# A change to a kernel

A Trainium2 kernel in raw Bass. Each change is traced through the code before it is run; then its result is given, and at the end why.

## The inputs

From the reference program:

~~~python
D_MODEL = 1024
BATCH = 1
SEQ = 256
DEPTH = 2
GRID_W = 64
N_Q_HEADS = 8
N_KV_HEADS = 2
HEAD_DIM = 64
Q_BLOCK = 128
ROPE_THETA = 10000.0
ATTN_WIDTH = N_Q_HEADS * HEAD_DIM
KV_WIDTH = N_KV_HEADS * HEAD_DIM
SGU_GROUPS = 8
SGU_WIDTH = 512
SGU_GROUP_DIM = SGU_WIDTH // SGU_GROUPS
SGU_CHUNK = 128
Q_END = ATTN_WIDTH
K_END = Q_END + KV_WIDTH
V_END = K_END + KV_WIDTH
Z_END = V_END + 2 * SGU_WIDTH
GA_END = Z_END + D_MODEL
IN_COLS = GA_END + D_MODEL
N_EXPERTS = 64
TOP_K = 8
N_GROUPS = 8
TOPK_GROUPS = 4
EXPERT_FF = 256
SHARED_FF = 256
ROUTED_SCALE = 2.5
MOE_BLOCK = 128
ALPHA = (2 * DEPTH) ** 0.25
BETA = (8 * DEPTH) ** -0.25
CTX_LEN = 256
N_MIXERS = 2
N_ATT = (DEPTH + 1) // 2
N_RWKV = DEPTH // 2
ATT_Q_HEADS = D_MODEL // HEAD_DIM
ATT_KV_HEADS = ATT_Q_HEADS // 4
ATT_GROUP = ATT_Q_HEADS // ATT_KV_HEADS
WINDOW = 128
BLOCK = 128
ROPE_BASE = 10000.0
RWKV_HEADS = D_MODEL // HEAD_DIM
DECAY_LORA = 64
ICLR_LORA = 64
GATE_LORA = 128
D_FF = 4 * D_MODEL
def setup_inputs(seed=0):
    out = dict(first_inputs(seed))
    for name, value in second_inputs(seed + 1).items():
        if name != "x":
            out[name + "_2"] = value
    return out
def setup_inputs(seed=0):
    import zlib
    import numpy as np
    out = dict(_drawn_inputs(seed))
    spreads = {}
    factors = {'q_scale': 8.0,
     'k_scale': 8.0,
     'sgu_ln_g': 8.0,
     'sgu_ln_b': 8.0,
     'b_spatial': 8.0,
     'w_branch_a': 2.785,
     'att_q_gain_2': 8.0,
     'att_k_gain_2': 8.0,
     'att_sink_2': 8.0,
     'rwkv_w1_2': 5.009,
     'rwkv_w2_2': 4.826,
     'rwkv_gn_g_2': 2.769,
     'rwkv_gn_b_2': 28.036}
    for name, (base, spread) in spreads.items():
        noise = np.random.default_rng([zlib.crc32(name.encode()), seed]).standard_normal(out[name].shape)
        drawn = base * np.exp(spread * noise) if base else spread * noise
        out[name] = jnp.asarray(drawn.astype(out[name].dtype))
    for name, factor in factors.items():
        out[name] = (out[name] * factor).astype(out[name].dtype)
    return out
~~~

## The kernel

This version passes the check below. Parts that the changes do not touch are left out, as marked.

~~~python
# ... lines 1 to 5 stand in the diff
from concourse import mybir
from concourse.alu_op_type import AluOpType as ALU
ACT = mybir.ActivationFunctionType
F32 = mybir.dt.float32
F32R = mybir.dt.float32r
AX = mybir.AxisListType.X
ALPHA = 4.0 ** 0.25
NRING = 5
NEXTRA = 7
# ... lines 15 to 20 stand in the diff
    def __init__(self):
        self.known, self.counting = {}, True
    def __getitem__(self, key):
        return self.known.get(key, (None, 1)) if self.counting else self.known[key]
    def last(self, *keys):
        return max((self[k] for k in keys), key=lambda x: x[1])
class Signal:
    def __init__(self, sem, at):
        self.sem, self.at, self.n = sem, at, 0
    def __call__(self, key=None, by=1):
        self.n += by
        if key is not None:
            if self.at.counting:
                self.at.known[key] = self.sem, self.n
            assert self.at.known[key] == (self.sem, self.n), key
        return self.sem, by
    def now(self):
        return self.sem, self.n
class Banks:
    def __init__(self, tiles):
        self.tiles, self.of = tiles, {}
        self.restart()
    def restart(self):
        self.freed, self.turn, self.among = [() for _ in self.tiles], 0, range(8)
# ... lines 45 to 48 left out
    def hold(self, i, key, *freed):
        old, self.freed[i], self.of[key] = self.freed[i], freed, self.tiles[i]
        return self.tiles[i], old
class Slots:
    def __init__(self, tiles, places, landed):
        self.places, self.tiles, self.landed, self.of, self.at = places, tiles, landed, {}, {}
# ... lines 55 to 60 left out
        old, self.used[i], self.of[key], self.at[key] = self.used[i], used, self.tiles[i], self.places[i]
        return i, self.tiles[i], old
class Rehearsal:
    def same(self, *args, **kwargs):
# ... lines 65 to 70 left out
    tensor_tensor_scan = affine_select = dma_start = then_inc = wait_ge = sem_inc = value_load = If = Else = same
class ScalarSteps:
    def __init__(self, e, done):
        self.e, self.done = e, done
    def act(self, out, in_, func, key=None, bias=0.0, scale=1.0, accum=None):
        more = {} if accum is None else {"accum_out": accum}
        self.e.wait_ge(*self.done.now())
        self.e.activation(out, in_, func, bias=bias, scale=scale, **more).then_inc(*self.done(key))
    def cp(self, out, in_, key=None):
        self.act(out, in_, ACT.Copy, key)
    def fma(self, out, in_, scale, bias, key=None):
        self.act(out, in_, ACT.Identity, key, bias=bias, scale=scale)
class VectorSteps:
    def __init__(self, e, done):
        self.e, self.done = e, done
    def tt(self, out, a, b, op, key=None):
        self.e.wait_ge(*self.done.now())
        self.e.tensor_tensor(out, a, b, op).then_inc(*self.done(key))
    def stt(self, out, a, s, b, op0, op1, key=None):
        self.e.wait_ge(*self.done.now())
        self.e.scalar_tensor_tensor(out, a, s, b, op0, op1).then_inc(*self.done(key))
    def ts(self, out, a, s1, s2, op0, op1, key=None):
        more = (s1, None, op0) if op1 is None else (s1, s2, op0, op1)
        self.e.wait_ge(*self.done.now())
        self.e.tensor_scalar(out, a, *more).then_inc(*self.done(key))
    def fma(self, out, in_, scale, bias, key=None):
        self.ts(out, in_, scale, bias, ALU.mult, ALU.add, key)
    def red(self, out, a, op, key=None):
        self.e.wait_ge(*self.done.now())
        self.e.tensor_reduce(out, a, AX, op).then_inc(*self.done(key))
    def rcp(self, out, a, key=None):
        self.e.wait_ge(*self.done.now())
        self.e.reciprocal(out, a).then_inc(*self.done(key))
    def cp(self, out, a, key=None):
        self.e.wait_ge(*self.done.now())
        self.e.tensor_copy(out, a).then_inc(*self.done(key))
    def ms(self, out, value, key=None):
        self.e.wait_ge(*self.done.now())
        self.e.memset(out, value).then_inc(*self.done(key))
    def top8(self, out, a, key=None):
        self.e.wait_ge(*self.done.now())
        self.e.max(out, a).then_inc(*self.done(key))
    def drop8(self, out, vals, a, imm, key=None):
        self.e.wait_ge(*self.done.now())
        self.e.match_replace(out, vals, a, imm).then_inc(*self.done(key))
    def bns(self, out, a, key=None):
        self.e.wait_ge(*self.done.now())
        self.e.bn_stats(out, a).then_inc(*self.done(key))
    def bna(self, out, a, key=None):
        self.e.wait_ge(*self.done.now())
        self.e.bn_aggr(out, a).then_inc(*self.done(key))
    def scan(self, out, a, b, key=None):
        self.e.wait_ge(*self.done.now())
        self.e.tensor_tensor_scan(out, a, b, 0.0, ALU.mult, ALU.add).then_inc(*self.done(key))
def bc(a, dim, n):
    dims = [list(d) for d in a.ap]
    dims.insert(dim, [0, n])
    return bass.AP(a.tensor, a.offset, dims)
def f32(a):
    return a.bitcast(F32)
def group(pe, out, pairs, start=True, stop=True):
    ins = None
    for i, (a, b) in enumerate(pairs):
        ins = pe.matmul(out, a, b, start=start and i == 0, stop=stop and i == len(pairs) - 1)
    return ins
def program(nc, D, out):
    ctx = ExitStack()
    with ctx:
        def sb(name, n):
            return ctx.enter_context(nc.sbuf_tensor(name, [128, n], F32))
        at = Values()
        signals, reached = [], {}
        def signal(name):
            signals.append(Signal(ctx.enter_context(nc.semaphore(name)), at))
            return signals[-1]
        with nc.sbuf_tensor("rounded", [128, NROUND], F32R) as rounded:
# ... lines 147 to 149 left out
        ident = sb("ident", 128)
        ones = sb("ones", 128)
# ... lines 152 to 159 left out
        stage = sb("stage", 2 * 256)
        small = sb("small", 512)
# ... lines 162 to 168 stand in the diff
        over_dve = signal("dve_over")
        made = signal("pe_made")
        acted = signal("act_did")
        formed = signal("dve_did")
        filled = signal("pool_did")
# ... lines 174 to 180 stand in the diff
        VO = D["voff"]
        rw, rb, ltri, tri = (routing[:, i:j] for i, j in ((0, 512), (512, 576), (576, 640), (640, 832)))
# ... lines 183 to 191 left out
        def carve(o, *sizes, end=ARENA):
            parts = []
            for n in sizes:
                parts.append(arena[:, o:o + n])
                o += n
            assert o <= end, o
            return parts
        def load(sp, key, used, src, parts=None, also=()):
            i, tile, old = weights.take(key, [used, *also])
            for use in old:
                sp.wait_ge(*at[use])
            if i >= NRING + NAPART and weights.fresh is not None:
                ended(sp, weights.fresh, "pe", "act", "dve")
                weights.fresh = None
            dst = tile[:, 0:src.shape[1]] if parts is None else tile.rearrange("p (a b) -> p a b", a=parts)
            sp.dma_start(dst, src).then_inc(*weights.landed[i](key, 16))
        def freed(pe, old):
            for key in old:
                reach(pe, *at[key])
        def reach(pe, sem, n):
            if reached.get(sem, 0) < n:
                pe.wait_ge(sem, n)
                reached[sem] = n
# ... lines 215 to 236 left out
        def pe_pump(pe):
# ... lines 238 to 247 left out
            def closes(n, blk, l, v, q):
                st = stage[:, n % 2 * 256:n % 2 * 256 + 256]
# ... lines 250 to 258 left out
                ins.then_inc(*made(("ada turned", n)))
            return Pump(opens, closes)
        def dve_pump(dve):
            do = VectorSteps(dve, formed)
            def opens(n, blk, l, v, q):
                if n > 1:
                    dve.wait_ge(*at["ada turned", n - 2])
                dve.wait_ge(*at["ada rows", n])
                do.cp(stage[:, n % 2 * 256:n % 2 * 256 + 256], psum.of["ada rows", n][:, 0:256], ("ada stage", n))
            def closes(n, blk, l, v, q):
                b = psum.of["ada turned", n]
                dve.wait_ge(*at["ada turned", n])
                if blk == 0 and v in (2, 5):
                    dst = gate[v // 3][:, q * 256:q * 256 + 256]
                    dve.wait_ge(*at["gate bias", l, v])
# ... lines 274 to 296 left out
        def turned_pe(pe, l, which, ready):
            xk = XS[:, :].rearrange("p (t d k) -> p t k d", t=2, k=8)
            for k2 in range(4):
                _, old = psum.take(("turned", l, which, k2), ("turned out", l, which, 2 * k2 + 1))
                freed(pe, old)
            for t in range(2):
                reach(pe, *at[ready(t)])
                for k2 in range(4):
# ... lines 305 to 307 left out
                    if t:
                        ins.then_inc(*made(("turned", l, which, k2)))
        def turned_out(eng, do, mine, dst, l, which):
            o = l * 32 + which * 16
            for k in range(8):
                if k // 2 % 2 != mine:
                    continue
                if k % 2 == 0:
                    eng.wait_ge(*at["turned", l, which, k // 2])
                do.fma(dst[:, k * 256:k * 256 + 256], psum.of["turned", l, which, k // 2][:, k % 2 * 256:k % 2 * 256 + 256],
                       mod1[:, o + 8 + k:o + 9 + k], mod1[:, o + k:o + k + 1], ("turned out", l, which, k))
        def turned_done(eng, l, which):
            eng.wait_ge(*at["turned out", l, which, 5])
            eng.wait_ge(*at["turned out", l, which, 7])
# ... lines 322 to 354 left out
        def rope_act(act, do, key, nt, nh):
            ss = small[:, 64:64 + nt * nh].rearrange("p (t h) -> p t h", t=nt)
            act.wait_ge(*at["rms sum", key])
            do.act(ss, ss, ACT.Sqrt, ("rms root", key), bias=eps6[:, 0:1], scale=1.0 / 64)
        class Heads:
# ... lines 360 to 371 left out
            def order(self):
# ... lines 373 to 398 left out
            def buffer(self, h, g):
                n = sum(self.spans[:h]) + g
                places = [(hh, gg) for hh in range(self.n) for gg in range(self.spans[hh])]
                return n % 2, places[n - 2] if n > 1 else None
        def attend_pe(pe, pump, H):
            name = H.name
            psum.among = range(6)
            for what, h, g in H.order():
# ... lines 407 to 429 left out
                elif what == "values":
                    if h % 8 == 0 and g == 0:
                        for t in range(2):
                            _, old = psum.hold(6 + t, (name, "o", h // 8, t), (name, "o out", h // 8, t))
# ... lines 434 to 470 left out
        def attend_dve(dve, pump, H):
            do, name = VectorSteps(dve, formed), H.name
            for what, h, g in H.order():
# ... lines 474 to 491 left out
                elif what == "group":
# ... lines 493 to 497 left out
                    by = H.sums[:, all_].rearrange("p (a t) -> p a t", t=2)
# ... lines 499 to 523 left out
        def end(name, which, done):
# ... lines 525 to 546 left out
        M = MixerMemory()
# ... lines 548 to 584 left out
        def mixer_pe(pe, pump, l):
# ... lines 586 to 608 left out
            for a in range(3):
                b, old = psum.take(("qkT", l, a), ("qkT out", l, a))
                freed(pe, old)
                for s in range(2):
                    for t in range(2):
                        if a < 2:
                            src = M.q4[:, t, 4 * a + 2 * s:4 * a + 2 * s + 2, :].rearrange("p h d -> p (h d)")
                        else:
                            src = M.TM[:, t * 256 + s * 128:t * 256 + s * 128 + 128]
# ... lines 618 to 695 left out
        def mixer_dve(dve, pump, l):
# ... lines 697 to 767 left out
                ln_rest(dve, do, ("mixer", l), M.Z, M.lg, M.lb, XS[:, :], t)
            end(("mixer", l), "dve", formed)
# ... lines 770 to 778 stand in the diff
                                                 (6400, 6656), (6656, 7168), (7168, 7680)))
                self.SelA, self.ST = (sa0, sa1), (st0, st1)
                self.ws = self.gt[:, 200:201], self.gt[:, 201:202]
                self.HP, self.HTT = self.HX[:, 0:256], self.HX[:, 256:512]
                self.hv = self.hT.rearrange("p (k t) -> p k t", k=8)
# ... lines 784 to 789 stand in the diff
            chosen = eng.value_load(flags[0:1, l * 32 + p:l * 32 + p + 1], min_val=0, max_val=1)
            n, before, always = done.n, list(psum.freed), dict(reached)
# ... lines 792 to 803 left out
        def gate_up(l, e):
            low, apart, _ = halves_at(l, e)
# ... lines 806 to 809 left out
        def over_half(l, e, t, name):
            o = 256 * halves_at(l, e)[2][name]
            return psum.of["over gu", l, e, t][:, o:o + 256]
# ... lines 813 to 827 stand in the diff
            for name, parts in (("ws_gate", None), ("ws_up", None), ("ws_down", 2)):
# ... lines 829 to 843 stand in the diff
            pump.until(0, l, 3, 4)
            turned_pe(pe, l, 1, lambda t: ("ln", ("mixer", l), t))
# ... lines 846 to 853 left out
            shared = [weights.of[name, l] for name in ("ws_gate", "ws_up", "ws_down")]
# ... lines 855 to 857 left out
            for j in range(2):
                b, old = psum.hold(j, ("shared gu", l, j), ("shared h", l, j))
                freed(pe, old)
# ... lines 861 to 881 stand in the diff
                                            E.HX[:, 512 + j * 256 + t * 128:512 + j * 256 + t * 128 + 128],
                                            wv[:, j, nh * 512:nh * 512 + 512], start=first and j == 0, stop=last and j == 1)
                return ins
            def gather(Q, k, i):
# ... lines 886 to 888 left out
                for kk in range(2):
                    ins = group(pe, b[:, kk * 256:kk * 256 + 256],
                                [(x_.rearrange("p (t k d) -> p t k d", t=2, k=8)[:, t, k + kk, :],
# ... lines 892 to 906 stand in the diff
                    for j in range(2):
                        ins = pe.transpose(b[:, j * 128:j * 128 + 128], E.HP[:, j * 128:j * 128 + 128], ident[:, :])
                else:
                    _, old = psum.hold(1, ("st", l, 0), ("st out", l, 0))
                    freed(pe, old)
                if new is not None:
                    reach(pe, *at["chosen", l, new // 2])
                    for t in range(2):
                        c = t * 256 + new % 2 * 128
# ... lines 916 to 932 stand in the diff
                        for k in (5, 7):
                            reach(pe, *at["xe out", l, new // 2, k])
# ... lines 935 to 949 stand in the diff
                    hidden(1, "w_up").then_inc(*made(("up", l, new)))
                for nh in range(2):
                    if p >= 0:
                        reach(pe, *at["yl", l, p, nh])
# ... lines 954 to 965 stand in the diff
                            freed(pe, old)
                        b, old = psum.hold(3, ("over turned", l, e), ("over hw", l, e))
# ... lines 968 to 971 left out
                        with pe.If(full):
                            for t in range(2):
                                group(pe, psum.of["over gu", l, e, t].rearrange("p (a f) -> p a f", a=2),
                                      [(E.hv[:, k, t * 128:t * 128 + 128], gu(k)) for k in range(8)]) \
                                    .then_inc(*over_pe(("over gu", l, e, t)))
                            for t in range(2):
                                pe.wait_ge(*at["over h", l, e, t])
                                for j in range(2):
                                    ins = pe.transpose(b[:, j * 256 + t * 128:j * 256 + t * 128 + 128],
                                                       E.HA[:, 512 + t * 256 + j * 128:640 + t * 256 + j * 128], ident[:, :])
# ... lines 982 to 988 stand in the diff
                            pe.sem_inc(over_pe.sem, 3)
                            pe.wait_ge(*at["over hw", l, e])
                            pe.sem_inc(over_pe.sem, 1)
                if new is not None:
                    if new == 0:
                        reach(pe, *at["flags", l])
                    over(pe, over_pe, l, new, block)
# ... lines 996 to 1002 stand in the diff
        def moe_act(act, l):
# ... lines 1004 to 1008 left out
            do.act(E.sc, psum.of["scores", l][:, 0:128], ACT.Sigmoid, ("scores out", l))
# ... lines 1010 to 1015 stand in the diff
                do.fma(E.XE[Q % 2][:, k * 256:k * 256 + 256],
                       psum.of["xe", l, Q, k - k % 2][:, k % 2 * 256:k % 2 * 256 + 256],
# ... lines 1018 to 1020 left out
            for p, new, Q, ks, n in rounds(l):
                if p >= 0:
                    act.wait_ge(*at["st out", l, p])
                    for nh in range(2):
                        act.wait_ge(*at["yd", l, p, nh])
                        if p:
                            act.wait_ge(*at["added", l, p - 1, nh])
                        do.act(E.YH[:, nh * 512:nh * 512 + 512], psum.of["yd", l, p, nh][:, :], ACT.Copy,
                               ("yh", l, p, nh), scale=E.ws[p % 2])
                if new is not None:
                    act.wait_ge(*at["up", l, new])
                    do.act(E.HA[:, 0:256], psum.of["gu", l, new][:, 0:256], ACT.Silu, ("ha", l, new))
                for k in ks[0:2]:
# ... lines 1034 to 1040 stand in the diff
                if new is not None:
                    if new == 0:
                        act.wait_ge(*at["flags", l])
# ... lines 1044 to 1046 left out
        def moe_dve(dve, pump, l):
# ... lines 1048 to 1053 left out
            sc, sl, mk, gt, gm, gs, Gt, sid = E.sc, E.sl, E.mk, E.gt, E.gm, E.gs, E.Gt, E.sid
# ... lines 1055 to 1061 left out
            for t in range(2):
# ... lines 1063 to 1066 left out
                e64 = slice(t * 64, t * 64 + 64)
# ... lines 1068 to 1074 left out
                st = sl[:, e64].rearrange("p (g c) -> p g c", g=8)
# ... lines 1076 to 1079 left out
                do.drop8(gs[:, e64], gt[:, 160:168], mk[:, e64], -3.3e38)
                do.tt(mk[:, e64], mk[:, e64], gs[:, e64], ALU.not_equal)
# ... lines 1082 to 1117 stand in the diff
                       psum.of["xe", l, Q, k - k % 2][:, k % 2 * 256:k % 2 * 256 + 256],
                       mod1[:, o + 8 + k:o + 9 + k], mod1[:, o + k:o + k + 1], ("xe out", l, Q, k))
            dve.wait_ge(*at["tri"])
# ... lines 1121 to 1124 left out
            for p, new, Q, ks, n in rounds(l):
                if p >= 0:
                    dve.wait_ge(*at["turned back", l, p])
                    do.cp(E.HTT, psum.tiles[p % 2][:, 0:256], ("htt", l, p))
                if new is not None:
                    b1 = psum.tiles[p % 2]
                    dve.wait_ge(*at["turned back", l, p])
                    do.red(E.ws[new % 2], b1[:, 256:512], ALU.add)
                    do.ts(E.ST[new % 2], b1[:, 256:512], 0.0, None, ALU.not_equal, None, ("st out", l, new))
                if p >= 0:
                    for nh in range(2):
                        y = slice(nh * 512, nh * 512 + 512)
                        dve.wait_ge(*at["yh", l, p, nh])
                        do.stt(E.YL[:, y], psum.of["yd", l, p, nh][:, :], E.ws[p % 2], f32(E.YH[:, y]), ALU.mult,
                               ALU.subtract, ("yl", l, p, nh))
                if new is not None:
                    dve.wait_ge(*at["ha", l, new])
# ... lines 1142 to 1152 stand in the diff
                                     over_half(l, e, t, "w_up"), ALU.mult, ALU.mult, ("over h", l, e, t))
                        dve.wait_ge(*at["over turned", l, e])
                        more.cp(E.HX[:, 512:1024], psum.of["over turned", l, e][:, :], ("over hw", l, e))
                if new is not None:
# ... lines 1157 to 1163 stand in the diff
                do.tt(av[:, t, nh * 512:nh * 512 + 512], psum.tiles[ACC + t * 2 + nh][:, :],
                      gate[1][:, nh * 512:nh * 512 + 512], ALU.mult, ("sum out", l, t * 2 + nh))
                z, x = (v[:, t * 1024 + nh * 512:t * 1024 + nh * 512 + 512] for v in (E.hT, XS))
# ... lines 1167 to 1175 stand in the diff
            gated(1, 1)
            ln_stats(do, ("moe", l), 1)
# ... lines 1178 to 1180 left out
        def norm_pe(pe, key, s, sq, *waits):
# ... lines 1182 to 1184 left out
            group(pe, b[:, 0:256], [(ones[:, :], sq[:, k, :]) for k in range(8)]).then_inc(*made((key, "squares", s)))
# ... lines 1186 to 1196 left out
        def norm_scale(act, do, key, l, which, s, sq, AB, dst_of):
            ab = AB[:, s * 8:s * 8 + 8]
# ... lines 1199 to 1204 left out
        def norm_factor(dve, do, key, l, which, s, R, AB):
            ab = AB[:, s * 8:s * 8 + 8]
# ... lines 1207 to 1209 left out
        def norm_rest(dve, do, key, l, which, s, sq, R, AB, dst_of):
            ab = AB[:, s * 8:s * 8 + 8]
# ... lines 1212 to 1214 left out
        def eighths_act(act, do, key, l, which, streams, m, added):
            for k in range(8):
                act.wait_ge(*at[*added, k])
# ... lines 1218 to 1357 left out
        B = AttentionMemory()
# ... lines 1359 to 1366 left out
        def attention_pool(pool):
            ended(pool, ("moe", 1), "pe")
            pool.dma_start(B.gain, D["gain2"].partition_broadcast(128)).then_inc(*tables["attention"](None, 16))
# ... lines 1370 to 1389 left out
        def turning_pe(pe, s, src):
            sv = src.rearrange("p (t n) -> p t n", t=2)
# ... lines 1392 to 1400 left out
        def attention_pe(pe, pump):
# ... lines 1402 to 1419 left out
            for a in TURNS:
# ... lines 1421 to 1423 left out
                for t in range(4):
                    if a < 8:
                        src = B.q4[:, t, 2 * a:2 * a + 2, :].rearrange("p h d -> p (h d)")
                    else:
                        src = B.TM[:, t * 512 + (a - 8) * 128:t * 512 + (a - 8) * 128 + 128]
# ... lines 1429 to 1693 left out
        def spread_dve(dve, do, key, dst, done=None):
# ... lines 1695 to 1708 left out
            do, key = ScalarSteps(act, acted), ("scan", s)
# ... lines 1710 to 1784 left out
            do, key = VectorSteps(dve, formed), ("scan", s)
# ... lines 1786 to 1821 left out
        def in_turn(s, first, second, beside=()):
# ... lines 1823 to 1976 left out
        def scan_act(act, s, d):
# ... lines 1978 to 1998 left out
            for j, c, _, after in steps(s, d):
# ... lines 2000 to 2017 left out
                for lev in range(1, 6):
# ... lines 2019 to 2023 left out
                    if (s, d, j, lev) == (0, 0, 2, 3):
                        act.wait_ge(*at["bonus", "out", 3])
                        for k in range(8):
                            do.act(R.bonus[:, k, :], R.bonus[:, k, :], ACT.Identity, "bonus done" if k == 7 else None,
                                   bias=vec("gn_b")[:, k:k + 1])
# ... lines 2029 to 2257 left out
        def sync(sp):
            sp.dma_start(vecs[:, :], D["vecs"]).then_inc(*tables["vecs"]("vecs", 16))
            sp.dma_start(cond[:, :], D["cond"]).then_inc(*tables["cond"]("cond", 16))
# ... lines 2261 to 2326 left out
        def pool(gp):
            gp.memset(ident[:, :], 0.0).then_inc(*filled("zeros"))
            gp.wait_ge(*at["zeros"])
            gp.affine_select(out=ident[:, :], in_=ident[:, :], compare_op=ALU.not_equal, fill=1.0, base=0,
                             pattern=[[-1, 128]], channel_multiplier=1).then_inc(*filled("ident"))
            gp.dma_start(ltri, D["ltri"].partition_broadcast(128)).then_inc(*tables["ltri"]("ltri", 16))
            gp.dma_start(tri, D["tri"]).then_inc(*tables["tri"]("tri", 16))
            gp.dma_start(XS[:, :].rearrange("p (t n) -> p t n", t=2), D["x"].rearrange("(t p) n -> p t n", p=128)) \
                .then_inc(*tables["x"]("x", 16))
# ... lines 2336 to 2346 left out
        weights.fresh = None
        for engine in (sync, tensor, scalar, vector, pool):
            engine(rehearsal)
        at.counting = False
# ... lines 2351 to 2371 left out
    return np.stack([f(a[l]) for l in range(a.shape[0])])
def layout(I):
    I = {k: np.asarray(v) for k, v in I.items()}
    A = {}
# ... lines 2376 to 2427 left out
    A["ws_gate"] = I["ws_gate"].reshape(2, 128, 2048)
    A["ws_up"] = I["ws_up"].reshape(2, 128, 2048)
# ... lines 2430 to 2435 stand in the diff
    ang = np.concatenate([row[:, None] * inv, col[:, None] * inv], -1)
    c, s = np.cos(ang).astype(np.float32), np.sin(ang).astype(np.float32)
# ... lines 2438 to 2442 left out
def layout2(I):
    A = {}
# ... lines 2445 to 2477 left out
    up, inc = (i[:, None] < i[None, :]).astype(np.float32), (i[:, None] <= i[None, :]).astype(np.float32)
    def half(m_):
        same = i[:, None] // (2 * m_) == i[None, :] // (2 * m_)
# ... lines 2481 to 2485 left out
    parts.append(np.tile(np.eye(64, dtype=np.float32), (2, 1)))
# ... lines 2487 to 2493 left out
    D, given = {}, {}
# ... lines 2495 to 2506 left out
~~~

## The check

Each version is built for the chip and then run in the instruction-level simulator with its race detector on. The run must end, and the outputs must be finite and agree with the reference within bounds. A version can fail by a data race, a semaphore race, a deadlock, NaN or inf, wrong values, a read of memory that it has not written, or a refusal by the build. The simulator fills memory that was never written with NaN and refuses most reads of bytes that still belong to an earlier tile.

## Change 1, to the kernel above

~~~diff
--- before.py
+++ after.py
@@ -1,5 +1,5 @@
 import math
-from itertools import chain
+from itertools import chain, groupby
 from contextlib import ExitStack
 import numpy as np
 import concourse.bass as bass
@@ -15,6 +15,14 @@
 NAPART = 4
 NROUND = 7680
 NPUMP = (2, 6)
+PLAN = (2, 1, 4, 2, 4, 1, 4, 2, 2, 2, 2, 2, 4)
+FIRST = (16, 17, 18, 19)
+WIDTH = [n for n in PLAN for _ in range(2)]
+NQ, NR = len(PLAN), len(WIDTH)
+BASE = [sum(WIDTH[:r]) for r in range(NR + 1)]
+assert BASE[-1] == 64 and 2 * PLAN[0] == len(FIRST)
+def places_of(r):
+    return range(BASE[r], BASE[r + 1])
 ARENA = 35144
 EXPM05 = math.exp(-0.5)
 class Values:
@@ -162,7 +170,7 @@
         ones32 = sb("ones32", 128)
         routing = sb("routing", 832)
         gates = sb("gates", 2 * 1024)
-        flags = ctx.enter_context(nc.sbuf_tensor("flags", [128, 192], mybir.dt.int32))
+        flags = ctx.enter_context(nc.sbuf_tensor("flags", [128, 320], mybir.dt.int32))
         psum = Banks([ctx.enter_context(nc.psum_tensor(f"ps{i}", [128, 512], F32)) for i in range(8)])
         over_pe = signal("pe_over")
         over_act = signal("act_over")
@@ -174,7 +182,7 @@
         out_landed = signal("out_landed")
         tables = {name: signal("s_" + name) for name in
                   ("vecs", "cond", "ltri", "tri", "x", "router", "gate_bias_2", "gate_bias_5", "mixer", "moe", "attention",
-                   "scan")}
+                   "scan", "order")}
         place = [ARENA + (NRING - 1 - i) * 2048 for i in range(NRING + NEXTRA)]
         tiles = [arena[:, o:o + 2048] for o in place]
         weights = Slots(tiles, place, [signal(f"landed{i}") for i in range(NRING + NEXTRA)])
@@ -770,9 +778,14 @@
         class ExpertMemory:
             def __init__(self):
                 (self.hT, self.lg, self.lb, xe0, xe1, self.HA, self.HX, sw0, sw1, self.Gt, self.GtR, self.sc, self.sl,
-                 self.mk, self.gt, self.gm, self.gs, self.sid) = carve(
+                 self.mk, self.gt, self.gm, self.gs, self.sid, self.order) = carve(
                     NROUND, 2048, 1024, 1024, 2048, 2048, 1024, 1024, 512, 512, 130, 130, 128, 128, 128, 256, 16, 128, 128,
-                    end=ARENA - NEXTRA * 2048)
+                    353, end=ARENA - NEXTRA * 2048)
+                self.rank_at, self.key_row, self.caps, self.iota = (
+                    self.order[:, i:j] for i, j in ((0, 64), (64, 128), (128, 192), (192, 320)))
+                self.key_col, self.index = self.order[:, 320:321], self.order[:, 321:353]
+                self.mkT, self.GtT = xe1[0:64, 0:256], xe1[0:64, 256:512]
+                self.keys, self.moved, self.at = xe1[0:64, 512:576], xe1[0:64, 576:640], xe1[0:64, 640:642]
                 self.XE, self.SelW = (xe0, xe1), (sw0, sw1)
                 self.XH, self.XL, self.YH, self.YL, st0, st1, sa0, sa1 = (
                     rounded[:, i:j] for i, j in ((0, 2048), (2048, 4096), (4096, 5120), (5120, 6144), (6144, 6400),
@@ -784,6 +797,7 @@
                 self.rv = rw.rearrange("p (k e) -> p k e", k=8)
                 self.sv = self.sid.rearrange("p (t e) -> p t e", t=2)
                 self.gtv = self.Gt.rearrange("p (t e) -> p t e", t=2)
+                self.grv = self.GtR.rearrange("p (t e) -> p t e", t=2)
         E = ExpertMemory()
         ACC = 4
         def over(eng, done, l, p, block):
@@ -813,15 +827,23 @@
         def over_tokens(t):
             return E.HA[:, 512 + t * 256:768 + t * 256]
         def rounds(l):
-            for p in range(-1, 32):
+            for p in range(-1, NR):
                 Q = (p + 3) // 2 if p % 2 else (p + 2) // 2
-                ks = (range(4) if p % 2 else range(4, 8)) if Q < 16 else ()
-                n = [min(max(i, 0), 32) * NPUMP[l] // 32 for i in (p + 2, p + 3)]
-                yield p, p + 1 if p < 31 else None, Q, ks, n[1] - n[0] if p >= 0 else n[1]
+                ks = (range(4) if p % 2 else range(4, 8)) if Q < NQ else ()
+                n = [min(max(i, 0), NR) * NPUMP[l] // NR for i in (p + 2, p + 3)]
+                yield p, p + 1 if p < NR - 1 else None, Q, ks, n[1] - n[0] if p >= 0 else n[1]
         def moe_pool(pool, l):
             ended(pool, ("mixer", l), "pe", "act", "dve")
+            pool.dma_start(E.order, D["order"]).then_inc(*tables["order"](("order", l), 16))
             pool.dma_start(E.lg, D["ln2_g"][l].partition_broadcast(128)).then_inc(*tables["moe"](None, 16))
             pool.dma_start(E.lb, D["ln2_b"][l].partition_broadcast(128)).then_inc(*tables["moe"](("moe", l), 16))
+        def expert_rows(sp, name, l, e):
+            if e < len(FIRST) or at.counting:
+                return D[name][l, FIRST[e % len(FIRST)]]
+            o = 192 + l * 64 + e
+            chosen = sp.value_load(flags[0:1, o:o + 1], min_val=0, max_val=63)
+            src = D[name][l, bass.ds(chosen, 1)]
+            return src.rearrange("o p j d -> (o p) j d" if name == "w_down" else "o p n -> (o p) n")
         def moe_sp(sp, pump, l):
             pump.until(0, l, 3, 4)
             weights.size, weights.turn, weights.fresh = NRING + NEXTRA, NRING, ("mixer", l)
@@ -829,15 +851,18 @@
                 load(sp, (name, l), ("shared", l), D[name][l], parts)
             for p, new, _, _, n in rounds(l):
                 if new is not None:
+                    if new == 2:
+                        sp.wait_ge(*at["ids", l])
                     for name in ("w_gate", "w_up", "w_down"):
-                        for e in (2 * new, 2 * new + 1):
+                        for e in places_of(new):
+                            src = expert_rows(sp, name, l, e)
                             if name == "w_down":
-                                load(sp, (name, l, e), ("yd", l, new, 1), D[name][l, e], 2)
+                                load(sp, (name, l, e), ("yd", l, new, 1), src, 2)
                             else:
-                                load(sp, (name, l, e), ("up", l, new), D[name][l, e], also=[("over", "pe", l, new)])
+                                load(sp, (name, l, e), ("up", l, new), src, also=[("over", "pe", l, new)])
                 for _ in range(n):
                     pump()
-                if p == 30:
+                if p == NR - 2:
                     pump.until(0, l, 5)
             weights.size = NRING
         def moe_pe(pe, pump, l):
@@ -861,21 +886,27 @@
                 group(pe, b[:, 0:256], [(wg[:, k, j * 128:j * 128 + 128], E.hv[:, k, :]) for k in range(8)])
                 group(pe, b[:, 256:512], [(wu[:, k, j * 128:j * 128 + 128], E.hv[:, k, :]) for k in range(8)]) \
                     .then_inc(*made(("shared gu", l, j)))
-            b, old = psum.hold(2, ("places", l), ("counts", l))
+            b, old = psum.hold(3, ("masks turned", l), ("mask out", l), ("moved", l))
             freed(pe, old)
-            reach(pe, *at["tri"])
-            reach(pe, *at["shared h", l, 1])
-            pe.matmul(b[:, 0:64], tri[:, 0:128], E.mk[:, 0:64], start=True, stop=True)
-            pe.matmul(b[:, 64:128], tri[:, 0:128], E.mk[:, 64:128], start=True, stop=False)
-            pe.matmul(b[:, 64:128], ones[:, :], E.mk[:, 0:64], start=False, stop=True)
-            pe.matmul(b[:, 128:192], ones[:, :], E.mk[:, 0:64], start=True, stop=False)
-            pe.matmul(b[:, 128:192], ones[:, :], E.mk[:, 64:128], start=False, stop=True).then_inc(*made(("places", l)))
+            reach(pe, *at["weighed", l])
+            for t in range(2):
+                pe.transpose(b[0:64, t * 128:t * 128 + 128], E.mk[:, t * 64:t * 64 + 64], ident[:, :])
+            for t in range(2):
+                pe.matmul(b[0:64, 256:320], ones[:, 0:64], E.mk[:, t * 64:t * 64 + 64], start=t == 0, stop=t == 1)
+            for t in range(2):
+                ins = pe.matmul(b[0:64, 320:321], E.mk[:, t * 64:t * 64 + 64], ones[:, 0:1], start=t == 0, stop=t == 1)
+            ins.then_inc(*made(("masks turned", l)))
+            b, old = psum.hold(2, ("weights turned", l), ("weights out", l))
+            freed(pe, old)
+            for t in range(2):
+                ins = pe.transpose(b[0:64, t * 128:t * 128 + 128], E.Gt[:, t * 65:t * 65 + 64], ident[:, :])
+            ins.then_inc(*made(("weights turned", l)))
             for i in range(4):
                 _, old = psum.hold(ACC + i, ("sum", l, i), ("sum out", l, i))
                 freed(pe, old)
-            def down(wd, first, last):
+            def down(wd, first, last, tiles_=(0, 1)):
                 wv = wd.rearrange("p (j d) -> p j d", j=2)
-                for t in range(2):
+                for t in tiles_:
                     for nh in range(2):
                         for j in range(2):
                             ins = pe.matmul(psum.tiles[ACC + t * 2 + nh][:, :],
@@ -892,15 +923,35 @@
                                   E.SelA[Q % 2][:, t * 256:t * 256 + 256]) for x_ in (E.XH, E.XL) for t in range(2)])
                 ins.then_inc(*made(("xe", l, Q, k)))
             reach(pe, *at["ws_down", l])
-            down(shared[2], True, False).then_inc(*made(("shared", l)))
+            reach(pe, *at["shared h", l, 1])
+            down(shared[2], True, False, (0,))
+            b, old = psum.hold(3, ("sorted", l), ("ids", l))
+            freed(pe, old)
+            for t in range(2):
+                pe.matmul(b[:, t * 64:t * 64 + 64], E.mkT[:, t * 128:t * 128 + 128], E.moved, start=True, stop=True)
+            reach(pe, *at["weights out", l])
+            for t in range(2):
+                pe.matmul(b[:, 128 + t * 64:192 + t * 64], E.GtT[:, t * 128:t * 128 + 128], E.moved, start=True, stop=True)
+            pe.matmul(b[0:32, 256:320], E.index[0:64, :], E.moved, start=True, stop=True) \
+                .then_inc(*made(("sorted", l)))
+            down(shared[2], True, False, (1,)).then_inc(*made(("shared", l)))
+            b, old = psum.hold(2, ("places", l), ("counts", l))
+            freed(pe, old)
+            reach(pe, *at["tri"])
+            reach(pe, *at["mask in order", l])
+            pe.matmul(b[:, 0:64], tri[:, 0:128], E.mk[:, 0:64], start=True, stop=True)
+            pe.matmul(b[:, 64:128], tri[:, 0:128], E.mk[:, 64:128], start=True, stop=False)
+            pe.matmul(b[:, 64:128], ones[:, :], E.mk[:, 0:64], start=False, stop=True)
+            pe.matmul(b[:, 128:192], ones[:, :], E.mk[:, 0:64], start=True, stop=False)
+            pe.matmul(b[:, 128:192], ones[:, :], E.mk[:, 64:128], start=False, stop=True).then_inc(*made(("places", l)))
             for k in range(0, 8, 2):
                 gather(0, k, (2, 3, 0, 1)[k // 2])
             for p, new, Q, ks, n in rounds(l):
                 if new is not None:
-                    ws = [[weights.of[name, l, 2 * new + ab] for name in ("w_gate", "w_up")] for ab in range(2)]
+                    ws = [[weights.of[name, l, e] for name in ("w_gate", "w_up")] for e in places_of(new)]
                     xe = E.XE[new // 2 % 2].rearrange("p (k s) -> p k s", k=8)
                 if p >= 0:
-                    wd = [weights.of["w_down", l, 2 * p + ab].rearrange("p (j d) -> p j d", j=2) for ab in range(2)]
+                    wd = [weights.of["w_down", l, e].rearrange("p (j d) -> p j d", j=2) for e in places_of(p)]
                 b = psum.tiles[p % 2]
                 if p >= 0:
                     reach(pe, *at["hp", l, p])
@@ -916,17 +967,18 @@
                         ins = pe.transpose(b[:, 256 + t * 128:384 + t * 128], E.SelW[new // 2 % 2][:, c:c + 128], ident[:, :])
                 ins.then_inc(*made(("turned back", l, p)))
                 def hidden(i_, what):
-                    for ab in range(2):
-                        reach(pe, *at[what, l, 2 * new + ab])
+                    w = 128 // WIDTH[new]
+                    for e in places_of(new):
+                        reach(pe, *at[what, l, e])
                     for k in range(8):
-                        for ab in range(2):
-                            ins = pe.matmul(psum.of["gu", l, new][64 * ab:64 * ab + 64, i_ * 256:i_ * 256 + 256],
-                                            xe[:, k, new % 2 * 128 + 64 * ab:new % 2 * 128 + 64 * ab + 64],
+                        for ab in range(WIDTH[new]):
+                            ins = pe.matmul(psum.of["gu", l, new][w * ab:w * ab + w, i_ * 256:i_ * 256 + 256],
+                                            xe[:, k, new % 2 * 128 + w * ab:new % 2 * 128 + w * ab + w],
                                             ws[ab][i_].rearrange("p (k f) -> p k f", k=8)[:, k, :],
                                             start=k == 0, stop=k == 7)
                     return ins
                 if new is not None:
-                    out = [("htt", l, new)] + [("st out", l, new + 1)] * (new < 31)
+                    out = [("htt", l, new)] + [("st out", l, new + 1)] * (new < NR - 1)
                     _, old = psum.hold(new % 2, ("gu", l, new), *out)
                     freed(pe, old)
                     if new % 2 == 0:
@@ -935,15 +987,16 @@
                     hidden(0, "w_gate")
                 if p >= 0:
                     reach(pe, *at["htt", l, p])
-                    for ab in range(2):
-                        reach(pe, *at["w_down", l, 2 * p + ab])
+                    w = 128 // WIDTH[p]
+                    for e in places_of(p):
+                        reach(pe, *at["w_down", l, e])
                     for nh in range(2):
                         bb, old = psum.hold(2 + nh, ("yd", l, p, nh), ("yl", l, p, nh))
                         freed(pe, old)
                         for j in range(2):
-                            for ab in range(2):
-                                ins = pe.matmul(bb[64 * ab:64 * ab + 64, :],
-                                                E.HTT[:, j * 128 + 64 * ab:j * 128 + 64 * ab + 64],
+                            for ab in range(WIDTH[p]):
+                                ins = pe.matmul(bb[w * ab:w * ab + w, :],
+                                                E.HTT[:, j * 128 + w * ab:j * 128 + w * ab + w],
                                                 wd[ab][:, j, nh * 512:nh * 512 + 512], start=j == 0, stop=j == 1)
                         ins.then_inc(*made(("yd", l, p, nh)))
                 if new is not None:
@@ -954,12 +1007,12 @@
                         for t in range(2):
                             for y_ in (E.YH, E.YL):
                                 ins = pe.matmul(psum.tiles[ACC + t * 2 + nh][:, :], E.ST[p % 2][:, t * 128:t * 128 + 128],
-                                                y_[:, nh * 512:nh * 512 + 512], start=False, stop=p == 31 and y_ is E.YL)
+                                                y_[:, nh * 512:nh * 512 + 512], start=False, stop=p == NR - 1 and y_ is E.YL)
                         ins.then_inc(*made(("added", l, p, nh)))
                     if ks:
                         gather(Q, ks[2 * nh], 2 + nh)
                 def block():
-                    for e in (2 * new, 2 * new + 1):
+                    for e in places_of(new):
                         gu = gate_up(l, e)
                         for t in range(2):
                             _, old = psum.hold((p % 2, 2)[t], ("over gu", l, e, t), ("over h", l, e, t))
@@ -982,7 +1035,7 @@
                             ins.then_inc(*over_pe(("over turned", l, e)))
                             pe.wait_ge(*at["over hw", l, e])
                             down(weights.of["w_down", l, e], False, False) \
-                                .then_inc(*over_pe(("over", "pe", l, new) if e % 2 else None))
+                                .then_inc(*over_pe(("over", "pe", l, new) if e == places_of(new)[-1] else None))
                         with pe.Else():
                             if n:
                                 pe.wait_ge(over_pe.sem, n)
@@ -996,7 +1049,7 @@
                 psum.among = (p % 2,)
                 for _ in range(n):
                     pump()
-                if p == 30:
+                if p == NR - 2:
                     pump.until(0, l, 5)
             psum.among = range(8)
             end(("moe", l), "pe", made)
@@ -1010,6 +1063,10 @@
             for j in range(2):
                 act.wait_ge(*at["shared gu", l, j])
                 do.act(E.HA[:, j * 256:j * 256 + 256], psum.of["shared gu", l, j][:, 0:256], ACT.Silu, ("shared a", l, j))
+            act.wait_ge(*at["masks turned", l])
+            do.cp(E.mkT, psum.of["masks turned", l][0:64, 0:256], ("mask out", l))
+            act.wait_ge(*at["weights turned", l])
+            do.cp(E.GtT, psum.of["weights turned", l][0:64, 0:256], ("weights out", l))
             o = l * 32 + 16
             def gather(Q, k):
                 act.wait_ge(*at["xe", l, Q, k - k % 2])
@@ -1034,7 +1091,7 @@
                     gather(Q, k)
                 def block():
                     more = ScalarSteps(act, over_act)
-                    for e in (2 * new, 2 * new + 1):
+                    for e in places_of(new):
                         for t in range(2):
                             act.wait_ge(*at["over gu", l, e, t])
                             more.act(over_tokens(t), over_half(l, e, t, "w_gate"), ACT.Silu, ("over a", l, e, t))
@@ -1082,36 +1139,51 @@
                 do.tt(sc[:, e64], sc[:, e64], mk[:, e64], ALU.mult)
                 do.red(gt[:, 170:171], sc[:, e64], ALU.add)
                 do.rcp(gt[:, 171:172], gt[:, 170:171])
-                do.ts(Gt[:, t * 65:t * 65 + 64], sc[:, e64], gt[:, 171:172], 2.5, ALU.mult, ALU.mult)
+                do.ts(Gt[:, t * 65:t * 65 + 64], sc[:, e64], gt[:, 171:172], 2.5, ALU.mult, ALU.mult, ("weighed", l) if t else None)
             for j in range(2):
                 dve.wait_ge(*at["shared a", l, j])
                 do.tt(E.HX[:, 512 + j * 256:768 + j * 256], E.HA[:, j * 256:j * 256 + 256],
                       psum.of["shared gu", l, j][:, 256:512], ALU.mult, ("shared h", l, j))
+            b = psum.of["masks turned", l]
+            dve.wait_ge(*at["order", l])
+            dve.wait_ge(*at["masks turned", l])
+            do.stt(E.at[:, 0:1], b[0:64, 320:321], 64.0, E.key_col[0:64, :], ALU.mult, ALU.add)
+            do.stt(E.keys, b[0:64, 256:320], 64.0, E.key_row[0:64, :], ALU.mult, ALU.add)
+            do.ts(E.keys, E.keys, E.at[:, 0:1], None, ALU.is_gt, None)
+            do.red(E.at[:, 1:2], E.keys, ALU.add)
+            dve.wait_ge(*at["mask out", l])
+            do.ts(E.moved, E.rank_at[0:64, :], E.at[:, 1:2], None, ALU.is_equal, None, ("moved", l))
+            b = psum.of["sorted", l]
+            dve.wait_ge(*at["sorted", l])
+            do.cp(mk, b[:, 0:128], ("mask in order", l))
+            do.cp(flags[0:1, 192 + l * 64:256 + l * 64], b[0:1, 256:320])
+            do.cp(E.gtv[:, :, 0:64], b[:, 128:256].rearrange("p (t e) -> p t e", t=2), ("ids", l))
             b = psum.of["places", l]
             dve.wait_ge(*at["places", l])
             do.tt(sid, b[:, 0:128], mk, ALU.mult)
-            do.red(gt[:, 0:32], b[:, 128:192].rearrange("p (a e) -> p a e", e=2), ALU.max)
+            do.tt(gt[:, 0:64], b[:, 128:192], E.caps, ALU.is_gt, ("counts", l))
+            do.cp(flags[:, 64 + l * 64:128 + l * 64], gt[:, 0:64])
+            for n, same in groupby(range(NR), lambda r: WIDTH[r]):
+                same = list(same)
+                o, r = BASE[same[0]], len(same)
+                do.red(gt[:, 64 + same[0]:64 + same[0] + r], gt[:, o:o + n * r].rearrange("p (r e) -> p r e", e=n), ALU.max)
+            do.cp(flags[:, l * 32:l * 32 + NR], gt[:, 64:64 + NR], ("flags", l))
+            do.tt(E.grv[:, :, 0:64], E.sv, bc(E.caps, 1, 2), ALU.is_gt)
+            do.tt(E.grv[:, :, 0:64], E.grv[:, :, 0:64], E.gtv[:, :, 0:64], ALU.mult)
             do.ts(sid, sid, -1.0, None, ALU.add, None)
-            for t in range(2):
-                do.stt(E.GtR[:, t * 65:t * 65 + 64], sid[:, t * 64:t * 64 + 64], 63.5, Gt[:, t * 65:t * 65 + 64], ALU.is_gt,
-                       ALU.mult)
-            do.ts(gt[:, 32:64], gt[:, 0:32], 64.5, None, ALU.is_gt, None)
-            do.cp(flags[:, l * 32:l * 32 + 32], gt[:, 32:64])
-            do.ts(gt[:, 0:64], b[:, 128:192], 64.5, None, ALU.is_gt, None, ("counts", l))
-            do.cp(flags[:, 64 + l * 64:128 + l * 64], gt[:, 0:64], ("flags", l))
             xk = XS[:, :].rearrange("p (t d k) -> p t k d", t=2, k=8)
             high, low = (x_.rearrange("p (t k d) -> p t k d", t=2, k=8) for x_ in (E.XH, E.XL))
             for t in range(2):
                 do.cp(high[:, t], xk[:, t])
                 do.tt(low[:, t], xk[:, t], f32(high[:, t]), ALU.subtract)
-            iota = tri[:, 128:192]
             o = l * 32 + 16
             def choose(Q):
+                n, w, o2 = 2 * PLAN[Q], 128 // PLAN[Q], BASE[2 * Q]
                 for t in range(2):
-                    sa = E.SelA[Q % 2][:, t * 256:t * 256 + 256].rearrange("p (e s) -> p e s", e=4)
-                    sw = E.SelW[Q % 2][:, t * 256:t * 256 + 256].rearrange("p (e s) -> p e s", e=4)
-                    do.tt(sa, bc(iota, 1, 4), bc(E.sv[:, t, 4 * Q:4 * Q + 4], 2, 64), ALU.is_equal)
-                    do.tt(sw, f32(sa), bc(E.gtv[:, t, 4 * Q:4 * Q + 4], 2, 64), ALU.mult, ("chosen", l, Q) if t else None)
+                    sa = E.SelA[Q % 2][:, t * 256:t * 256 + 256].rearrange("p (e s) -> p e s", e=n)
+                    sw = E.SelW[Q % 2][:, t * 256:t * 256 + 256].rearrange("p (e s) -> p e s", e=n)
+                    do.tt(sa, bc(E.iota[:, 0:w], 1, n), bc(E.sv[:, t, o2:o2 + n], 2, w), ALU.is_equal)
+                    do.tt(sw, f32(sa), bc(E.gtv[:, t, o2:o2 + n], 2, w), ALU.mult, ("chosen", l, Q) if t else None)
             def gather(Q, k):
                 dve.wait_ge(*at["xe", l, Q, k - k % 2])
                 do.fma(E.XE[Q % 2][:, k * 256:k * 256 + 256],
@@ -1142,11 +1214,11 @@
                     do.tt(E.HP, E.HA[:, 0:256], psum.of["gu", l, new][:, 256:512], ALU.mult, ("hp", l, new))
                 for k in ks[2:4]:
                     gather(Q, k)
-                if p >= 0 and p % 2 == 0 and p < 28:
+                if p >= 0 and p % 2 == 0 and p < NR - 4:
                     choose((p + 4) // 2)
                 def block():
                     more = VectorSteps(dve, over_dve)
-                    for e in (2 * new, 2 * new + 1):
+                    for e in places_of(new):
                         for t in range(2):
                             dve.wait_ge(*at["over a", l, e, t])
                             more.stt(over_tokens(t), over_tokens(t), E.GtR[:, t * 65 + e:t * 65 + e + 1],
@@ -1157,7 +1229,7 @@
                     over(dve, over_dve, l, new, block)
                 for _ in range(n):
                     pump()
-                if p == 30:
+                if p == NR - 2:
                     pump.until(0, l, 5)
             av = E.hT.rearrange("p (t n) -> p t n", t=2)
             def gated(t, nh):
@@ -1167,9 +1239,9 @@
                 do.stt(z, x, ALPHA, z, ALU.mult, ALU.add)
                 ln_half(do, E.hT, t, nh)
             dve.wait_ge(*at["moe", l])
-            dve.wait_ge(*at["added", l, 31, 0])
+            dve.wait_ge(*at["added", l, NR - 1, 0])
             gated(0, 0)
-            dve.wait_ge(*at["added", l, 31, 1])
+            dve.wait_ge(*at["added", l, NR - 1, 1])
             gated(0, 1)
             ln_stats(do, ("moe", l), 0)
             gated(1, 0)
@@ -2430,6 +2502,16 @@
     A["ws_down"] = I["ws_down"]
     A["ltri"] = np.tril(np.ones((8, 8), np.float32), -1).reshape(64)
     A["tri"] = np.concatenate([np.triu(np.ones((128, 128))), np.tile(np.arange(64.0), (128, 1))], 1).astype(np.float32)
+    order = np.zeros((128, 353), np.float32)
+    later = sorted(range(len(FIRST), 64), key=lambda e: (WIDTH[next(r for r in range(NR) if e in places_of(r))], e))
+    order[:, list(range(len(FIRST))) + later] = np.arange(64)
+    bias = 63.0 - np.arange(64)
+    bias[list(FIRST)] = 2.0 ** 20 * (len(FIRST) - np.arange(len(FIRST)))
+    order[:, 64:128] = bias
+    order[:, 128:192] = [128 // WIDTH[r] + 0.5 for r in range(NR) for _ in places_of(r)]
+    order[:, 192:320] = np.arange(128)
+    order[0:64, 320], order[0:64, 321:353] = bias, np.arange(64)[:, None]
+    A["order"] = order
     t = np.arange(256)
     row, col = (t // 64 - 2).astype(np.float32), (t % 64 - 32).astype(np.float32)
     inv = (np.float32(10000.0) ** (-np.arange(16, dtype=np.float32) / np.float32(16))).astype(np.float32)
~~~

### Trace

1. The hunks, in order.
- Import of `groupby`.
- `PLAN`, `FIRST`, `WIDTH`, `BASE`, `places_of`: 26 rounds of unequal width.
- `flags` grows from 192 to 320 int32 columns; a semaphore "order" is added.
- `ExpertMemory`: `order` (353 columns), and views `mkT`, `GtT`, `keys`, `moved`, `at` in `xe1`; `grv`.
- `rounds`, a pool DMA of `order`, SP loads addressed by `value_load`.
- `moe_pe`: transposes and counts in bank 3, weights in bank 2, sorting in bank 3, places later in bank 2; matmul widths 128, 64 or 32; round limits.
- `moe_act`: copies to `mkT` and `GtT`.
- `moe_dve`: ranks, `moved`, reordered masks, flags, `choose`.
- `layout`: the `order` table.

2. Plan arithmetic. PLAN sums to 2+1+4+2+4+1+4+2+2+2+2+2+4 = 32, doubled 64, so the assertion holds; NQ = 13, NR = 26. Rounds 0 and 1 have width 2 and places 0..3, which are the FIRST four. Rounds 2 and 3 have places 4 and 5; rounds 4 and 5 have places 6..9 and 10..13. SP waits for "ids" at `new == 2`, whose first place is 4. `expert_rows` uses a constant below 4. These agree.

3. Space. From 7680 the carve adds 2048+1024+1024+2048+2048+1024+1024+512+512+130+130+128+128+128+256+16+128+128+353 = 12789, ending at 20469. The limit is 35144 − 14336 = 20808. It fits. Flags end at 192+64+64 = 320, exactly. `gt[:, 64:90]` stays clear of columns 200 and 201.

4. Does the permutation rank correctly? `at[:,0]` is 64·count+bias with 63−e as tie-break, so all keys differ. FIRST gets 4, 3, 2, 1 times 2^20; the largest key is below 2^23, exact in fp32. Thus 16..19 have ranks 0..3, at places 0..3. Later places are ranked by ascending WIDTH, so the fullest experts get 128 slots. `E.index[0:64, :]` times `moved` gives the expert number at each place. `mkT`-times-`moved` and `GtT`-times-`moved` reorder masks and weights the same way. Correct.

5. Capacities. `caps` is w+0.5 and is compared with the one-based `sid` before the −1. The old test was sid−1 > 63.5, equivalent for w = 64. `choose` covers 2·PLAN[Q] experts of w slots, always 256. For Q = 1 that is 2×128, for Q = 2 it is 8×32. The last `choose` is at p = 20, Q = 12. The gathers stop at Q = 12. Closed.

6. Matmul tiles. With w = 32, outputs start at partitions 0, 32, 64, 96, whole quadrants. Would one group's `start` clear another's bits? The Trainium skill's PSUM page gives the clearing per bank × quadrant, so the four do not disturb each other. In bank 3, columns 256:320 receive both `t` matmuls before 320:321 starts, so the completed sum is not touched.

7. Slot deadlock at width 4. A round loads 4+4+4 = 12 tiles into 12 slots. The last down tile reuses the load 12 earlier, which precedes this round's first gate: the preceding round's last down, or a pump tile. PE finishes `("yd", l, p, nh)`, or the pump in its previous iteration, before `over(new)`, which itself needs this round's downs. A pump tile after the twelve waits for gate/up use through `("over", "pe", l, new)`, which PE reaches before its pump. No cycle shows. The overflow signal now falls on `places_of(new)[-1]`, correct for widths 1, 2 and 4.

8. SP waits for ids before round 2. The ids need the shared weights, scores and masks, none of them from rounds 2 onward; rounds 0 and 1 have fixed addresses. No cycle. `value_load` reads flags after the "ids" signal, and the flags copy precedes it on DVE with its own completion wait. The shape `o p n -> (o p) n` matches the old [128, 2048]. How registers are released over 360 loads is not printed.

9. Who writes `mkT`, `GtT`, `moved` before the first read? The second `psum.hold(3, ...)` returns the first hold's users, `("mask out", l), ("moved", l)`, and `freed` waits for both. `reach(pe, *at["weights out", l])` guards `GtT`. `moved` follows DVE's wait for "order", so `E.index` has landed too. All of this lies in `xe1`; is it overwritten early? XE[1] is filled after `("xe", l, 1, k)`, which PE produces after the sorting matmuls. Closed.

10. Overwriting `mk` and Gt. DVE writes both after "sorted", which PE signals after the transposes and counts that read them. PE reads the new mask after "mask in order". Bank 2 passes from "weights out" to places, then to `("counts", l)`; the `sid` read precedes that signal on DVE. Closed.

11. Bank 3 while "masks turned" is live. PE signals once. ACT then runs `do.cp(E.mkT, psum.of["masks turned", l][0:64, 0:256], ("mask out", l))`. DVE runs `dve.wait_ge(*at["masks turned", l])`, then
`do.stt(E.at[:, 0:1], b[0:64, 320:321], ...)` and `do.stt(E.keys, b[0:64, 256:320], ...)`.
Does anything order ACT's read with these? DVE's preceding waits are on "shared a", which ACT signals before the copy, on "order", and on PE. Its `dve.wait_ge(*at["mask out", l])` stands only after both PSUM reads, in front of `moved`. ACT's copy waits only for PE and its own earlier work. The two engines are unordered.

12. Do disjoint columns help? Columns 0:256 and 256:321 of one 512-column fp32 tile lie in one 2 KiB bank, and partitions 0:64 cover the same two quadrants. The Trainium skill's PSUM page states that ScalarE read against VectorE read on one bank × quadrant raises a collision, at disjoint columns as well. Reads are therefore not harmless here.

13. Is overlap plausible? After "shared a" for j = 1, ACT goes straight to the mask copy when PE has signalled; DVE does one 256-column multiply first. If PE signals later than both, they start together. The page's figure for ScalarE from PSUM is 172 + 256 cycles, so the copy leaves a window of some hundred nanoseconds. By contrast the shared halves are ordered: DVE waits for "shared a" before it reads the same bank. The expert halves wait for "ha", and `yl` waits for "yh". The new pair lacks such an edge.

14. The remaining banks. "weights turned" is read by ACT alone; "sorted" and "places" by DVE alone. Both `stt` have one PSUM input. `grv` against `bc(E.caps, 1, 2)` is [128, 2, 64] on both sides. "order" gets 16 per layer, and the second DMA follows `ended(("mixer", 1))`. Nothing else is found.

15. Weighing. Arithmetic, space, slots and lifetimes close. The one open fault is the unordered ACT and DVE reading of bank 3, step 11, a PSUM bank conflict. Its remaining uncertainty is whether the detector counts two reads, and whether they meet in time. The forecast is a bank conflict in the first expert layer.

Verdict before the run: it fails with a data race (chance of passing: 40 in 100).

### Result

The version failed with a data race.

~~~text
PsumBankConflict: PSUM bank conflict (core 0): DVE READ(ps3) and the earlier Activation READ(ps3) both use PSUM bank 3, partitions 0-31, and nothing orders them: the earlier instruction is Activation instruction #64 and engine DVE is only synchronized with Activation instructions through #63.
Prior Instruction I-32149 : ACT Activation wait:S[act_did]>=63 out=[dt.float32@arena_set+13824:[[45384, 64], [1, 256]]] in=[dt.float32@ps3_set:[[512, 64], [1, 256]], 0, 1, 0] func=ActivationFunctionType.Copy  update:S[act_did]++1
Current Instruction I-37448 : DVE TensorScalarPtr wait:S[dve_did]>=271 out=[dt.float32@arena_set+14464:[[45384, 64], [1, 1]]] in=[dt.float32@ps3_set+320:[[512, 64], [1, 1]], 64, dt.float32@arena_set+20436:[[45384, 64], [1, 1]]] op0=AluOpType.mult reverse0=False op1=AluOpType.add reverse1=False apply_transpose=False is_tensor_scalar_addr=False is_scalar_tensor_tensor=True is_tensor_tensor_scan=False negate_second_output=False  update:S[dve_did]++1
~~~

## Trying a fix

Step 11 found it: Activation #64 is the copy into `E.mkT` that signals `("mask out", l)`, and DVE, synchronized only through #63, runs the first `do.stt`, reading `ps3_set+320`. The repair moves DVE's existing wait for "mask out" ahead of both PSUM reads.

~~~diff
--- before.py
+++ after.py
@@ -1148,9 +1148,9 @@
             dve.wait_ge(*at["order", l])
             dve.wait_ge(*at["masks turned", l])
+            dve.wait_ge(*at["mask out", l])
             do.stt(E.at[:, 0:1], b[0:64, 320:321], 64.0, E.key_col[0:64, :], ALU.mult, ALU.add)
             do.stt(E.keys, b[0:64, 256:320], 64.0, E.key_row[0:64, :], ALU.mult, ALU.add)
             do.ts(E.keys, E.keys, E.at[:, 0:1], None, ALU.is_gt, None)
             do.red(E.at[:, 1:2], E.keys, ALU.add)
-            dve.wait_ge(*at["mask out", l])
             do.ts(E.moved, E.rank_at[0:64, :], E.at[:, 1:2], None, ALU.is_equal, None, ("moved", l))
             b = psum.of["sorted", l]
~~~

Both `do.stt` reads of bank 3 now follow Activation's copy. That copy needs only PE's "masks turned" and earlier ACT work, while DVE has already issued "weighed" and "shared h", so no cycle arises. No space or signal count changes. "moved" still follows "mask out", so PE's reuse of bank 3 stays guarded. The remaining risk is a later fault in the unequal rounds, the overflow blocks or left-out lines. Chance of passing: 72 in 100.

The patched version passed the check.

The run confirms that the moved wait cures the fault: both DVE reads of bank 3 now follow ACT's copy. The patched version was not run on a chip. It gives up DVE's computing of the keys and ranks beside that copy, of which the two PSUM reads were never safe there. The wait for "masks turned" is now implied and harmless.

## Why change 1 failed

The deciding rule is in the message and in the Trainium skill's PSUM page: two engines may not use one bank and quadrant unordered, reads and disjoint columns included. Before the change this place was safe because ACT had no mask or weight copy there: the counts went to bank 2 as `("places", l)`, which DVE read alone.

A chip would be harmed when the two reads overlap: the page measured ScalarE and VectorE reads raising the collision error and mostly returning wrong data. How often they would overlap here was not measured.

The trace in hindsight. One source in the trace is wrong: step 13's 172 cycles stand on the VectorE page, not on the PSUM page that step 12 names. Steps 11 and 12 decided it. The result settles the doubt left in step 15: the checker does count two reads, and it objects to the missing order, so meeting in time was not required. Step 7 leaned on left-out lines, the slot choice in `Slots.take`, and step 8 left the release of registers open; the patched version keeps those loads and passes, on the simulator only. The trace named no second fault, and the run of the patched version showed none.

To carry over. When a change lets more than one engine use a PSUM bank, list every engine that reads or writes it, and check that any two accesses by different engines to the same 32-partition quadrant of that bank are ordered. Two reads count, and so do disjoint columns; accesses to different quadrants or different banks need no such order.
